# A change to a kernel

A Trainium2 kernel in Tile for eight cores. Each change is traced through the code before it is run; then its result is given, and at the end why.

## The inputs

From the reference program:

~~~python
D_MODEL = 1024
BATCH = 1
SEQ = 1024
DEPTH = 1
POOL_WINDOWS = (2, 4, 8, 16)
POOL_GROUPS = len(POOL_WINDOWS)
POOL_GROUP_DIM = D_MODEL // 8
POOL_WIDTH = POOL_GROUPS * POOL_GROUP_DIM
DN_HEAD_DIM = 128
DN_HEADS = D_MODEL // 128
DN_WIDTH = DN_HEADS * DN_HEAD_DIM
CONV_WIDTH = 4
CHUNK = 64
FFN_HIDDEN = ((8 * D_MODEL // 3) + 127) // 128 * 128
N_SUBLAYERS = 3
RMS_EPS = 1e-6
L2_EPS = 1e-6
MIX_IN_SIZES = (POOL_WIDTH, DN_WIDTH, DN_WIDTH, DN_WIDTH, DN_WIDTH, DN_HEADS, DN_HEADS, D_MODEL, D_MODEL)
MIX_IN_WIDTH = int(sum(MIX_IN_SIZES))
MIX_IN_SPLITS = tuple(int(s) for s in np.cumsum(MIX_IN_SIZES)[:-1])
kernel_name = "hybrid_pool_deltanet_macaron_adaln"
_drawn_inputs = setup_float32
def setup_float32(seed: int = 0) -> dict:
    key = jax.random.key(0)
    ks = jax.random.split(key, 20)
    D, L, F = D_MODEL, DEPTH, FFN_HIDDEN
    def nrm(k, shape, fan_in):
        return jax.random.normal(k, shape, jnp.float32) * fan_in ** -0.5
    x = jax.random.normal(ks[0], (BATCH, SEQ, D), jnp.float32)
    c = jax.random.normal(ks[1], (BATCH, D), jnp.float32)
    ada_w = 0.5 * nrm(ks[2], (L, D, N_SUBLAYERS * 3 * D), D)
    ada_b = 0.01 * jax.random.normal(ks[3], (L, N_SUBLAYERS * 3 * D), jnp.float32)
    norm_g = 1.0 + 0.05 * jax.random.normal(ks[4], (L, N_SUBLAYERS, D), jnp.float32)
    ffn1_w_in = nrm(ks[5], (L, D, 2 * F), D)
    ffn1_w_out = nrm(ks[6], (L, F, D), F)
    ffn2_w_in = nrm(ks[7], (L, D, 2 * F), D)
    ffn2_w_out = nrm(ks[8], (L, F, D), F)
    mix_w_in = nrm(ks[9], (L, D, MIX_IN_WIDTH), D)
    conv_w = nrm(ks[10], (L, CONV_WIDTH, 3 * DN_WIDTH), CONV_WIDTH)
    a_log = jnp.log(jax.random.uniform(ks[11], (L, DN_HEADS), jnp.float32, minval=1.0, maxval=16.0))
    dt = jnp.exp(jax.random.uniform(ks[12], (L, DN_HEADS), jnp.float32,
                                    minval=math.log(1e-3), maxval=math.log(1e-1)))
    dt_bias = dt + jnp.log(-jnp.expm1(-dt))
    dn_norm_g = 1.0 + 0.05 * jax.random.normal(ks[13], (L, DN_HEAD_DIM), jnp.float32)
    pool_w = nrm(ks[14], (L, POOL_GROUPS, POOL_GROUP_DIM, POOL_GROUP_DIM), POOL_GROUP_DIM)
    pool_scale = 1.0 + 0.1 * jax.random.normal(ks[15], (L, POOL_WIDTH), jnp.float32)
    pool_proj = nrm(ks[16], (L, POOL_WIDTH, D), POOL_WIDTH)
    dn_proj = nrm(ks[17], (L, DN_WIDTH, D), DN_WIDTH)
    mix_w_out = nrm(ks[18], (L, D, D), D)
    final_g = 1.0 + 0.05 * jax.random.normal(ks[19], (D,), jnp.float32)
    return {"x": x, "c": c, "ada_w": ada_w, "ada_b": ada_b, "norm_g": norm_g,
            "ffn1_w_in": ffn1_w_in, "ffn1_w_out": ffn1_w_out,
            "ffn2_w_in": ffn2_w_in, "ffn2_w_out": ffn2_w_out,
            "mix_w_in": mix_w_in, "conv_w": conv_w, "a_log": a_log, "dt_bias": dt_bias,
            "dn_norm_g": dn_norm_g, "pool_w": pool_w, "pool_scale": pool_scale,
            "pool_proj": pool_proj, "dn_proj": dn_proj, "mix_w_out": mix_w_out,
            "final_g": final_g}
def setup_float32(seed=0):
    import zlib
    import numpy as np
    out = dict(_drawn_inputs(seed))
    spreads = {}
    factors = {'ada_b': 6.341, 'norm_g': 3.496, 'dn_norm_g': 8.0, 'pool_scale': 3.628}
    for name, (base, spread) in spreads.items():
        noise = np.random.default_rng([zlib.crc32(name.encode()), seed]).standard_normal(out[name].shape)
        drawn = base * np.exp(spread * noise) if base else spread * noise
        out[name] = __import__('jax').numpy.asarray(drawn.astype(out[name].dtype))
    for name, factor in factors.items():
        out[name] = (out[name] * factor).astype(out[name].dtype)
    return out
def setup_inputs():
    return {k: jnp.asarray(v).astype(jnp.bfloat16) for k, v in setup_float32(0).items()}
~~~

## The kernel

This version passes the check below.

~~~python
import numpy as np
import ml_dtypes
from concourse import mybir
import concourse.bass as bass
AF = mybir.ActivationFunctionType
ALU = mybir.AluOpType
BF = mybir.dt.bfloat16
F32 = mybir.dt.float32
AX = mybir.AxisListType
G8 = [list(range(8))]
ALLC = ("core_a", "core_b", "hbm")
T = 1024
D = 1024
TB = 256
NB = T // TB
NT = TB // 128
HS = 352
MT = [(0, 128), (128, 128), (256, 96)]
EPS = 1e-6
def input_shard_spec():
    return {
        "x": (None, None, ALLC),
        "c": (None, ALLC),
        "ada_w": (None, ALLC, None),
        "ffn1_w_out": (None, ALLC, None),
        "ffn2_w_out": (None, ALLC, None),
        "a_log": (None, ALLC),
        "dt_bias": (None, ALLC),
        "pool_proj": (None, None, ALLC),
        "dn_proj": (None, None, ALLC),
        "mix_w_out": (None, None, ALLC),
    }
def _const_bf():
    p = np.arange(128)
    ident = np.eye(128, dtype=np.float32)
    cols = [ident]
    j = p[:, None]
    i = p[None, :]
    for l in range(7):
        m = ((j >> (l + 1)) == (i >> (l + 1))) & (((j >> l) & 1) == 0) & (((i >> l) & 1) == 1)
        cols.append(m.astype(np.float32))
    return np.concatenate(cols, axis=1).astype(ml_dtypes.bfloat16)
def _const_f32():
    p = np.arange(128)
    ident = np.eye(128, dtype=np.float32)
    upper = (p[:, None] <= p[None, :]).astype(np.float32)
    neg = np.where(p[:, None] <= p[None, :], 0.0, -1e30).astype(np.float32)
    return np.concatenate([ident, upper, neg], axis=1)
def _core_table():
    rows = []
    for r in range(8):
        w = 2 ** (1 + r // 2)
        onehot = [1.0 if s == r else 0.0 for s in range(8)]
        cont = [1.0 if w >= 4 else 0.0, 1.0 if w >= 8 else 0.0, 1.0 if w >= 16 else 0.0]
        corr = [w / min(t + 1, w) for t in range(16)]
        rows.append(onehot + cont + [1.0 / w] + corr + [0.0] * 4)
    return np.array(rows, dtype=np.float32)
def kernel(tc, ins, outs):
    nc = tc.nc
    out = outs[0]
    mm = nc.tensor.matmul
    from contextlib import ExitStack
    with ExitStack() as es:
        P1 = es.enter_context(tc.tile_pool(name="const", bufs=1))
        PB = es.enter_context(tc.tile_pool(name="blk", bufs=1))
        PW = es.enter_context(tc.tile_pool(name="work", bufs=2))
        es0 = ExitStack()
        PX = es.enter_context(tc.tile_pool(name="xch", bufs=2))
        P0 = es0.enter_context(tc.tile_pool(name="start", bufs=1))
        PF = es.enter_context(tc.tile_pool(name="pffn", bufs=2, space=bass.MemoryType.PSUM))
        PP = es.enter_context(tc.tile_pool(name="pmix", bufs=2, space=bass.MemoryType.PSUM))
        PS = es.enter_context(tc.tile_pool(name="psml", bufs=2, space=bass.MemoryType.PSUM))
        def ffb():
            return PF.tile([128, 2, 256], F32, name="ffb")
        def ffw():
            return PF.tile([128, 512], F32, name="ffw", tag="ffb")
        def big():
            return PP.tile([128, 512], F32, name="big")
        par = [0]
        def sml():
            return PS.tile([128, 512], F32, name="sml", tag="sml%d" % par[0])
        def smlb():
            return PS.tile([128, 1024], BF, name="smlb", tag="sml%d" % par[0])
        cbf_d = nc.inline_tensor(_const_bf(), name="cbf_d")
        cf_d = nc.inline_tensor(_const_f32(), name="cf_d")
        ct_d = nc.inline_tensor(_core_table(), name="ct_d")
        pid = nc.sync.partition_id()
        MW = TB + 2 * NT
        rows = P0.tile([128, 128], BF, name="rows")
        rows2 = P0.tile([32, 128], BF, name="rows2")
        c1 = P0.tile([1, 128], BF, name="c1")
        idt = P1.tile([128, 128], BF, name="idt")
        cbf = P1.tile([128, 7 * 128], BF, name="cbf")
        cf = P1.tile([128, 3 * 128], F32, name="cf")
        ctab = P1.tile([128, 32], F32, name="ctab")
        adaw = [P0.tile([128, n], BF, name="adaw%d" % i) for i, n in enumerate((2048, 4096))]
        xo = P0.tile([128, 8, 128], BF, name="xo")
        xm = P1.tile([128, NB, MW], BF, name="xm")
        w1i = P1.tile([128, 8, 2, HS], BF, name="w1i")
        w1o = P1.tile([128, 3, 1024], BF, name="w1o", tag="wo")
        w2i = [None]
        w2o = [None]
        wm = P1.tile([128, 8, 834], BF, name="wm")
        dnp = P1.tile([128, 8, 128], BF, name="dnp")
        mxo = P1.tile([128, 8, 128], BF, name="mxo")
        ppj = P0.tile([128, 4, 128], BF, name="ppj")
        plw = P0.tile([128, 4, 128], BF, name="plw")
        fgo = P1.tile([128, 128], BF, name="fgo")
        hsc = P0.tile([128, 2], BF, name="hsc")
        SYNC = mybir.DependencyInfo(mybir.DependencyClass.Sync, mybir.DependencyReason.DATA)
        hist = []
        PACE = 3
        sq_ = nc.sync.dma_start
        aq_ = nc.scalar.dma_start
        def ld(out, in_, **kw):
            d = nc.sync.dma_start(out=out, in_=in_, **kw)
            if len(hist) >= PACE:
                tc.add_manual_dep(d.ins, hist[-PACE].ins.name, SYNC, reason="paced load")
            hist.append(d)
        sq_(out=xo[:], in_=ins["x"][0].rearrange("(p t) n -> p t n", p=128))
        aq_(out=c1[:], in_=ins["c"][:, :])
        d_ada0 = aq_(out=adaw[0][:], in_=ins["ada_w"][0][:, 0:2048])
        sq_(out=idt[:], in_=cbf_d[:, 0:128])
        aq_(out=rows[0:72, :], in_=ins["ada_b"][0].rearrange("(a b) -> a b", b=128))
        aq_(out=rows[72:96, :], in_=ins["norm_g"][0].rearrange("s (a b) -> (s a) b", b=128))
        wv = ins["ffn1_w_in"][0].rearrange("(k p) n -> p k n", p=128)
        sq_(out=w1i[:, :, 0, :], in_=wv[:, :, bass.ds(pid * HS, HS)])
        d_w11 = sq_(out=w1i[:, :, 1, :], in_=wv[:, :, bass.ds(pid * HS + 2816, HS)])
        tc.add_manual_dep(d_w11.ins, d_ada0.ins.name, SYNC, reason="paced load")
        def load_wo(dst, src):
            ld(dst[:, 0:2, :], src[0:256, :].rearrange("(m p) n -> p m n", p=128))
            ld(dst[0:96, 2, :], src[256:352, :])
        def loads():
            load_wo(w1o, ins["ffn1_w_out"][0])
            ld(ctab[:], ct_d[bass.ds(pid, 1), :].partition_broadcast(128))
            ld(adaw[1][:, 0:2048], ins["ada_w"][0][:, 2048:4096])
            ld(adaw[1][:, 2048:4096], ins["ada_w"][0][:, 4096:6144])
            for pt in range(3):
                ld(rows2[pt * 4:pt * 4 + 4, :], ins["conv_w"][0][:, bass.ds(pid * 128 + pt * 1024, 128)])
            ld(rows2[12:13, :], ins["dn_norm_g"][:, :])
            ld(rows2[13:17, :], ins["pool_scale"][0].rearrange("(a b) -> a b", b=128))
            mwv = ins["mix_w_in"][0].rearrange("(k p) n -> p k n", p=128)
            ld(wm[:, :, 768:832], mwv[:, :, bass.ds(pid * 64, 64)])
            ld(wm[:, :, 832:833], mwv[:, :, bass.ds(pid + 4608, 1)], allow_slow_non_contiguous=True)
            ld(wm[:, :, 833:834], mwv[:, :, bass.ds(pid + 4616, 1)], allow_slow_non_contiguous=True)
            for q, off in ((1, 1536), (0, 512), (2, 2560), (3, 3584), (4, 4624), (5, 5648)):
                ld(wm[:, :, q * 128:(q + 1) * 128], mwv[:, :, bass.ds(pid * 128 + off, 128)])
            ld(hsc[:, 0:1], ins["a_log"][0:1, 0:1].partition_broadcast(128))
            ld(hsc[:, 1:2], ins["dt_bias"][0:1, 0:1].partition_broadcast(128))
            ld(cf[:], cf_d[:, :])
            ld(cbf[:], cbf_d[:, 128:1024])
            ld(plw[:], ins["pool_w"][0].rearrange("g c d -> c g d"))
            ld(ppj[:], ins["pool_proj"][0].rearrange("(g d) n -> d g n", d=128))
            ld(dnp[:], ins["dn_proj"][0].rearrange("(k p) n -> p k n", p=128))
            ld(mxo[:], ins["mix_w_out"][0].rearrange("(k p) n -> p k n", p=128))
            ld(fgo[:], ins["final_g"][bass.ds(pid * 128, 128)].unsqueeze(0).partition_broadcast(128))
        ident = idt[:]
        def lmask(l):
            return cbf[:, 128 * l:128 * (l + 1)]
        identf = cf[:, 0:128]
        upperf = cf[:, 128:256]
        negm = cf[:, 256:384]
        onesb = P1.tile([128, 128], BF, name="onesb")
        nc.gpsimd.memset(onesb[:], 1.0)
        nhalf = P1.tile([128, 8], F32, name="nhalf")
        nc.gpsimd.memset(nhalf[:], -0.5)
        onerow = P1.tile([128, TB], BF, name="onerow")
        nc.gpsimd.memset(onerow[:], 1.0)
        S = P1.tile([128, 128], BF, name="S")
        nc.gpsimd.memset(S[:], 0.0)
        qkvr = P1.tile([128, 3, T + 4], BF, name="qkvr")
        nc.gpsimd.memset(qkvr[:, :, 0:4], 0.0)
        xpT = P1.tile([66, T + 16], F32, name="xpT")
        nc.gpsimd.memset(xpT[:, 0:16], 0.0)
        def rsq(dst, src):
            nc.gpsimd.tensor_tensor(dst, src, nhalf[:, 0:src.shape[-1]], ALU.pow)
        strm = [None]
        def exchange(dst, src, kind, pat, st=None):
            with tc.collective(replica_groups=G8, shared_outs=[dst], sems=1, stream=strm[0]) as cc:
                (recv,) = cc.sems
                inc = cc.remote_dma_broadcast_einops(dst, src, remote_sem=recv, **{kind: pat})
                cc.wait_inc(recv, inc, acquire=[dst])
                return cc.last_trigger
        evc = [0]
        def evac(dst, src):
            evc[0] += 1
            if evc[0] % 2:
                nc.vector.tensor_copy(dst, src)
            else:
                nc.scalar.activation(dst, src, AF.Copy)
        def silu2(dst, psrc, th):
            nc.scalar.activation(th, psrc, AF.Tanh, scale=0.5)
            nc.vector.scalar_tensor_tensor(dst, th, 1.0, psrc, ALU.add, ALU.mult)
        def send_x(msg, pq, tag):
            sqo = PW.tile([128, TB], BF, name="sqo")
            nc.vector.tensor_tensor(sqo[:], msg[:, 0:TB], msg[:, 0:TB], ALU.mult)
            for tt in range(NT):
                mm(pq[:, tt:tt + 1], lhsT=sqo[:, tt * 128:(tt + 1) * 128], rhs=onesb[:, 0:1], start=True, stop=True)
            nc.vector.tensor_copy(msg[:, TB:MW].bitcast(F32), pq[:, 0:NT])
            xa = (pl[0] if tag == "xb" else PX).tile([128, 8, MW], BF, name=tag, bufs=3 if tag == "xs" else 2)
            exchange(xa[:].bitcast(F32), msg.bitcast(F32), "repeat", "R p f -> S p R f")
            return xa
        pl = [None]
        def rowbcast(vec, idm):
            pb = sml()
            for tt in range(NT):
                mm(pb[:, tt * 128:(tt + 1) * 128], lhsT=vec[:, tt:tt + 1].broadcast_to([128, 128]), rhs=idm, start=True, stop=True)
            return pb
        def norm_mod(xa):
            st = PW.tile([128, NT], F32, name="st")
            sb_ = PW.tile([128, NT], BF, name="stb")
            nc.vector.tensor_reduce(st[:], xa[:, :, TB:MW].bitcast(F32).rearrange("p r t -> p t r"), AX.X, ALU.add)
            nc.gpsimd.tensor_scalar(st[:], st[:], 1.0 / D, EPS, ALU.mult, ALU.add)
            rsq(sb_[:], st[:])
            pb = rowbcast(sb_, ident)
            rb = PW.tile([128, TB], BF, name="rb")
            nc.scalar.activation(rb[:], pb[:, 0:TB], AF.Copy)
            for k4 in range(2):
                ks_ = slice(k4 * 4, k4 * 4 + 4)
                nc.vector.tensor_tensor(xa[:, ks_, 0:TB], xa[:, ks_, 0:TB], rb[:].unsqueeze(1).broadcast_to([128, 4, TB]), ALU.mult)
            return xa
        pxo = PF.tile([128, 8, 128], BF, name="pxo", tag="ffb")
        for t in range(8):
            nc.tensor.transpose(pxo[:, t, :], xo[:, t, :], ident)
        pxv = pxo[:].rearrange("n t (b p) -> n b p t", b=NB)
        xs = []
        for b in range(NB):
            dst = xm[:, b, 0:TB].rearrange("n (p t) -> n p t", t=8)
            evac(dst, pxv[:, b])
        def stage_x(b):
            pq = big()
            xs.append(send_x(xm[:, b, :], pq, "xs"))
            yield
        csil = P1.tile([128, 1], BF, name="csil")
        cth = P0.tile([128, 1], F32, name="cth")
        csf = P0.tile([128, 1], F32, name="csf")
        pc = smlb()
        nc.tensor.transpose(pc[:, 0:1], c1[:], ident[0:1, 0:1])
        silu2(csf[:], pc[:, 0:1], cth[:])
        nc.vector.tensor_scalar(csil[:], csf[:], 0.5, None, ALU.mult)
        def ada_part(aw, lo, hi, nm):
            n = hi - lo
            pa = ffw()
            for j in range(n):
                mm(pa[:, j:j + 1], lhsT=aw[:, j * 128:(j + 1) * 128], rhs=csil[:], start=True, stop=True)
            am = P1.tile([128, n], F32, name="am" + nm)
            nc.vector.tensor_copy(am[:], pa[:, 0:n])
            ar = P1.tile([128, 8, n], F32, name="ar" + nm)
            trig = exchange(ar[:], am[:], "repeat", "R p f -> S p R f")
            return ar, trig
        rowsT = P1.tile([128, 96], F32, name="rowsT")
        mod = P1.tile([128, 72], F32, name="mod")
        gA = P1.tile([128, 3, 8], F32, name="gA")
        def ada_fin(ar, lo, hi):
            nc.vector.tensor_reduce(mod[:, lo:hi], ar[:].rearrange("p r c -> p c r"), AX.X, ALU.add)
            nc.vector.tensor_add(mod[:, lo:hi], mod[:, lo:hi], rowsT[:, lo:hi])
        def mk_gA(s):
            nc.vector.scalar_tensor_tensor(gA[:, s, :], mod[:, s * 24 + 8:s * 24 + 16], 1.0, rowsT[:, 72 + 8 * s:80 + 8 * s], ALU.add, ALU.mult)
        strm[0] = "ada"
        ar0, trig0 = ada_part(adaw[0], 0, 16, "0")
        hist.extend([trig0] * PACE)
        loads()
        prw = smlb()
        nc.tensor.transpose(prw[:, 0:96], rows[0:96, :], ident[0:96, 0:96])
        nc.vector.tensor_copy(rowsT[:], prw[:, 0:96])
        for b in range(3):
            strm[0] = "blk%d" % b
            next(stage_x(b))
        hg = P1.tile([128, 3], F32, name="hg")
        tmp8 = P1.tile([128, 8], F32, name="tmp8")
        shb = P1.tile([128, 3, 8], BF, name="shb")
        dg = P1.tile([128, 2, 128], BF, name="dg")
        def own_gate(s):
            nc.vector.tensor_mul(tmp8[:], mod[:, s * 24 + 16:s * 24 + 24], ctab[:, 0:8])
            nc.vector.tensor_reduce(hg[:, s:s + 1], tmp8[:], AX.X, ALU.add)
            nc.vector.tensor_scalar(hg[:, s:s + 1], hg[:, s:s + 1], 0.5 if s == 1 else 0.25, None, ALU.mult)
        def fold(w, n, s, eng):
            nc.vector.tensor_copy(shb[:, s, :], mod[:, s * 24:s * 24 + 8])
            br = P1.tile([128, n], BF, name="brow%d" % s, tag="brow%d" % (s % 2))
            nc.gpsimd.memset(br[:], 0.0)
            h_ = n // 2
            pb0, pb1 = ffw(), ffw()
            for k in range(8):
                for c0, pb in ((0, pb0), (h_, pb1)):
                    mm(pb[0:1, 0:h_], lhsT=shb[:, s, k:k + 1], rhs=w[:, k, c0:c0 + h_], start=(k == 0), stop=(k == 7))
                eng.tensor_scalar(w[:, k, :], w[:, k, :], gA[:, s, k:k + 1], 0.0, ALU.mult, ALU.add)
            nc.scalar.activation(br[0:1, 0:h_], pb0[0:1, 0:h_], AF.Copy)
            nc.scalar.activation(br[0:1, h_:n], pb1[0:1, 0:h_], AF.Copy)
            return br
        hs = {}
        def run_norm(b):
            strm[0], par[0] = "blk%d" % b, b % 2
            hs[b] = norm_mod(xs[b])
        run_norm(0)
        strm[0] = "ada"
        ada_fin(ar0, 0, 16)
        mk_gA(0)
        brows = [None] * 3
        brows[0] = fold(w1i[:].rearrange("p k u n -> p k (u n)"), 2 * HS, 0, nc.vector)
        r2T = P1.tile([128, 18], F32, name="r2T")
        cdiag = P1.tile([128, 12, 128], BF, name="cdiag")
        wcomb = P1.tile([64, 8, 128], BF, name="wcomb")
        nalog = P1.tile([128, 1], F32, name="nalog")
        dtb = P1.tile([128, 1], F32, name="dtb")
        dng = r2T[:, 17:18]
        def setup_steps():
            ar1, _ = ada_part(adaw[1], 16, 48, "1")
            aw2 = P0.tile([128, 4096], BF, name="adaw2", tag="adaw1")
            ld(aw2[:, 0:3072], ins["ada_w"][0][:, 6144:9216])
            yield
            ada_fin(ar1, 16, 48)
            mk_gA(1)
            own_gate(0)
            own_gate(1)
            nc.vector.tensor_scalar(dg[:, 0, :], ident, hg[:, 0:1], None, ALU.mult)
            yield
            nc.scalar.activation(nalog[:], hsc[:, 0:1], AF.Exp)
            nc.vector.tensor_scalar(nalog[:], nalog[:], -1.0, None, ALU.mult)
            nc.vector.tensor_copy(dtb[:], hsc[:, 1:2])
            pr2 = smlb()
            nc.tensor.transpose(pr2[:, 0:17], rows2[0:17, :], ident[0:17, 0:17])
            nc.vector.tensor_copy(r2T[:, 0:17], pr2[:, 0:17])
            nc.vector.tensor_scalar(dng, r2T[:, 12:13], 0.5, None, ALU.mult)
            for j in (4, 5, 6, 7, 0, 1, 2, 3, 8, 9, 10, 11):
                nc.gpsimd.tensor_scalar(cdiag[:, j, :], ident, r2T[:, j:j + 1], 0.0, ALU.mult, ALU.add)
            yield
            brows[1] = fold(wm[:], 834, 1, nc.vector)
            yield
            ar2, _ = ada_part(aw2, 48, 72, "2")
            yield
            for g in range(4):
                nc.vector.tensor_scalar(ppj[:, g, :], ppj[:, g, :], r2T[:, 13 + g:14 + g], None, ALU.mult)
            pwT = P0.tile([128, 4, 128], BF, name="pwT")
            ppw = smlb()
            for g in range(4):
                nc.tensor.transpose(ppw[:, g * 128:(g + 1) * 128], plw[:, g, :], ident)
            nc.vector.tensor_copy(pwT[:].rearrange("p g n -> p (g n)"), ppw[:, 0:512])
            for g2 in range(2):
                pwc = sml()
                for q in range(4):
                    r = g2 * 4 + q
                    mm(pwc[0:64, q * 128:(q + 1) * 128], lhsT=pwT[:, r // 2, (r % 2) * 64:(r % 2) * 64 + 64], rhs=ppj[:, r // 2, :], start=True, stop=True)
                nc.vector.tensor_copy(wcomb[:, g2 * 4:g2 * 4 + 4, :].rearrange("p g n -> p (g n)"), pwc[0:64, :])
            es0.close()
            pl[0] = es.enter_context(tc.tile_pool(name="late", bufs=2, reuse_waits="tile"))
            yield
            w2i[0] = P1.tile([128, 8, 2, HS], BF, name="w2i", tag="w1i")
            w2v = ins["ffn2_w_in"][0].rearrange("(k p) n -> p k n", p=128)
            ld(w2i[0][:, :, 0, :], w2v[:, :, bass.ds(pid * HS, HS)])
            ld(w2i[0][:, :, 1, :], w2v[:, :, bass.ds(pid * HS + 2816, HS)])
            w2o[0] = P1.tile([128, 3, 1024], BF, name="w2o", tag="wo")
            load_wo(w2o[0], ins["ffn2_w_out"][0])
            yield
            ada_fin(ar2, 48, 72)
            mk_gA(2)
            own_gate(2)
            nc.vector.tensor_scalar(dg[:, 1, :], ident, hg[:, 2:3], None, ALU.mult)
            brows[2] = fold(w2i[0][:].rearrange("p k u n -> p k (u n)"), 2 * HS, 2, nc.vector)
            yield
        def ffn_hidden(h, wi, brow):
            act = PW.tile([128, 3, TB], BF, name="act")
            for m, (m0, mn) in enumerate(MT):
                p = ffb()
                for u in range(2):
                    for k in range(8):
                        mm(p[0:mn, u, 0:TB], lhsT=wi[:, k, u, m0:m0 + mn], rhs=h[:, k, 0:TB], start=(k == 0), stop=False)
                    mm(p[0:mn, u, 0:TB], lhsT=brow[:, u * HS + m0:u * HS + m0 + mn], rhs=onerow[:], start=False, stop=True)
                sg = PW.tile([128, TB], F32, name="sg")
                silu2(sg[0:mn, :], p[0:mn, 0, 0:TB], sg[0:mn, :])
                nc.vector.tensor_tensor(act[0:mn, m, :], sg[0:mn, :], p[0:mn, 1, 0:TB], ALU.mult)
                yield
            return act
        def ffn_out(act, wo):
            ai = PW.tile([128, 8, TB], BF, name="a2i")
            for s2 in range(4):
                po = ffb()
                for u in range(2):
                    s_ = s2 * 2 + u
                    for m, (m0, mn) in enumerate(MT):
                        mm(po[:, u, 0:TB], lhsT=wo[0:mn, m, s_ * 128:(s_ + 1) * 128], rhs=act[0:mn, m, :], start=(m == 0), stop=(m == 2))
                if s2 == 1:
                    nc.vector.tensor_copy(ai[:, s2 * 2:s2 * 2 + 2, :], po[:])
                else:
                    nc.scalar.activation(ai[:, s2 * 2:s2 * 2 + 2, :], po[:], AF.Copy)
                if s2 == 1:
                    yield
            ao = PW.tile([128, 8, TB], BF, name="a2o")
            exchange(ao[:], ai[:], "rearrange", "R p S f -> S p R f")
            return ao
        BX, DX, MX, MX1 = {}, {}, {}, {}
        S_state = [S]
        ra, rb_ = {}, {}
        def stage_b1(b):
            t0 = b * TB
            P_ = "%d" % (b % 2)
            x1, xa = ra[b]
            h = norm_mod(xa)
            yield
            bm = brows[1]
            PL = pl[0]
            def proj(c0, rows_):
                p = big()
                for k in range(8):
                    mm(p[0:rows_, 0:TB], lhsT=wm[:, k, c0:c0 + rows_], rhs=h[:, k, 0:TB], start=(k == 0), stop=False)
                mm(p[0:rows_, 0:TB], lhsT=bm[:, c0:c0 + rows_], rhs=onerow[:], start=False, stop=True)
                return p
            px = proj(768, 66)
            nc.vector.tensor_copy(xpT[:, 16 + t0:16 + t0 + TB], px[0:66, 0:TB])
            yield
            pba = sml()
            for tt in range(NT):
                nc.tensor.transpose(pba[:, 2 * tt:2 * tt + 2], xpT[64:66, 16 + t0 + tt * 128:16 + t0 + (tt + 1) * 128], identf[64:66, 64:66])
            sc = PW.tile([128, 16, NT], F32, name="sc", bufs=4)
            pbv = pba[:, 0:2 * NT].rearrange("p (t c) -> p c t", c=2)
            BETA, AX_, SP, GG, RK, RQ, BR, BRR, IRK, EG, EKD, NEK, KD, TMP, QSC, NGC = range(16)
            nc.scalar.activation(sc[:, BETA, :], pbv[:, 0, :], AF.Tanh, scale=0.5)
            nc.vector.tensor_scalar(sc[:, BETA, :], sc[:, BETA, :], 1.0, 0.5, ALU.add, ALU.mult)
            nc.vector.tensor_scalar(sc[:, AX_, :], pbv[:, 1, :], dtb[:, 0:1], None, ALU.add)
            nc.vector.scalar_tensor_tensor(sc[:, TMP, :], sc[:, AX_, :], -1.0, sc[:, AX_, :], ALU.mult, ALU.max)
            nc.scalar.activation(sc[:, SP, :], sc[:, TMP, :], AF.Exp, scale=-1.0)
            hy = PW.tile([128, 4, NT], F32, name="hy")
            nc.vector.tensor_scalar(hy[:, 0, :], sc[:, SP, :], -0.306853, 1.0, ALU.mult, ALU.add)
            nc.vector.tensor_mul(hy[:, 0, :], hy[:, 0, :], sc[:, SP, :])
            for _ in range(2):
                nc.scalar.activation(hy[:, 1, :], hy[:, 0, :], AF.Exp)
                nc.vector.scalar_tensor_tensor(hy[:, 2, :], sc[:, SP, :], 1.0, hy[:, 1, :], ALU.add, ALU.add)
                nc.vector.reciprocal(hy[:, 2, :], hy[:, 2, :])
                nc.vector.scalar_tensor_tensor(hy[:, 3, :], sc[:, SP, :], 1.0, hy[:, 1, :], ALU.add, ALU.subtract)
                nc.vector.tensor_mul(hy[:, 3, :], hy[:, 3, :], hy[:, 2, :])
                nc.vector.scalar_tensor_tensor(hy[:, 0, :], hy[:, 3, :], 2.0, hy[:, 0, :], ALU.mult, ALU.add)
            nc.vector.tensor_copy(sc[:, SP, :], hy[:, 0, :])
            nc.vector.scalar_tensor_tensor(sc[:, SP, :], sc[:, AX_, :], 0.0, sc[:, SP, :], ALU.max, ALU.add)
            nc.vector.tensor_scalar(sc[:, GG, :], sc[:, SP, :], nalog[:, 0:1], None, ALU.mult)
            for q in (1, 0, 2):
                p = proj(q * 128, 128)
                dst = qkvr[:, q, 4 + t0:4 + t0 + TB]
                nc.scalar.activation(dst, p[:, 0:TB], AF.Copy)
                yield
            pR = sml()
            for tt in range(NT):
                mm(pR[:, tt * 128:(tt + 1) * 128], lhsT=sc[:, GG, tt:tt + 1].broadcast_to([128, 128]), rhs=upperf, start=True, stop=True)
            pG = sml()
            mm(pG[:, 0:NT], lhsT=upperf, rhs=sc[:, GG, :], start=True, stop=True)
            nc.vector.tensor_copy(sc[:, NGC, :], pG[:, 0:NT])
            rlast = PW.tile([128, NT], F32, name="rlast")
            nc.vector.tensor_copy(rlast[:], pR[:, 0:TB].rearrange("p (t c) -> p t c", c=128)[:, :, 127])
            nc.vector.tensor_sub(sc[:, EKD, :], rlast[:], sc[:, NGC, :])
            dT = PW.tile([128, TB], F32, name="dT")
            for tt in range(NT):
                nc.vector.scalar_tensor_tensor(dT[:, tt * 128:(tt + 1) * 128], pR[:, tt * 128:(tt + 1) * 128], sc[:, NGC, tt:tt + 1], negm, ALU.subtract, ALU.min)
            DT = PW.tile([128, TB], BF, name="DT")
            eR = PW.tile([128, TB], BF, name="eR")
            eL = PW.tile([128, NT], F32, name="eL", bufs=4)
            nc.scalar.activation(DT[:], dT[:], AF.Exp)
            nc.scalar.activation(eR[:], pR[:, 0:TB], AF.Exp)
            nc.scalar.activation(eL[:], rlast[:], AF.Exp)
            nc.scalar.activation(sc[:, EG, :], sc[:, NGC, :], AF.Exp)
            nc.scalar.activation(sc[:, EKD, :], sc[:, EKD, :], AF.Exp)
            cv = []
            for q in (1, 0, 2):
                p = big()
                for j in range(4):
                    o = t0 + 1 + j
                    mm(p[:, 0:TB], lhsT=cdiag[:, q * 4 + j, :], rhs=qkvr[:, q, o:o + TB], start=(j == 0), stop=(j == 3))
                c_ = PW.tile([128, TB], BF, name="cv%d" % q)
                th = PW.tile([128, TB], F32, name="th")
                silu2(c_[:], p[:, 0:TB], th[:])
                cv.append(c_)
                yield
            ks, qs, vs = cv
            pn = sml()
            for w_, src in ((0, ks), (1, qs)):
                s2 = PW.tile([128, TB], BF, name="s2" + P_)
                nc.vector.tensor_tensor(s2[:], src[:], src[:], ALU.mult)
                for tt in range(NT):
                    mm(pn[:, w_ * NT + tt:w_ * NT + tt + 1], lhsT=s2[:, tt * 128:(tt + 1) * 128], rhs=onesb[:, 0:1], start=True, stop=True)
            n2 = PW.tile([128, 2, NT], F32, name="n2")
            n2f = n2[:].rearrange("p a b -> p (a b)")
            nc.vector.tensor_scalar(n2f, pn[:, 0:2 * NT], 0.25, EPS, ALU.mult, ALU.add)
            rkq = sc[:, RK:RQ + 1, :].rearrange("p a b -> p (a b)")
            rsq(rkq, n2f)
            nc.vector.tensor_mul(sc[:, IRK, :], n2[:, 0, :], sc[:, RK, :])
            nc.vector.tensor_scalar(rkq, rkq, 0.5, None, ALU.mult)
            nc.vector.tensor_mul(sc[:, BR, :], sc[:, BETA, :], sc[:, RK, :])
            nc.vector.tensor_mul(sc[:, BRR, :], sc[:, BR, :], sc[:, RK, :])
            nc.vector.tensor_scalar(sc[:, NEK, :], sc[:, EG, :], -1.0, None, ALU.mult)
            nc.vector.tensor_mul(sc[:, KD, :], sc[:, EKD, :], sc[:, RK, :])
            pz = proj(384, 128)
            zs = PW.tile([128, TB], BF, name="zs", bufs=4)
            th = PW.tile([128, TB], F32, name="th")
            silu2(zs[:], pz[:, 0:TB], th[:])
            yield
            pk = smlb()
            for tt in range(NT):
                nc.tensor.transpose(pk[:, tt * 128:(tt + 1) * 128], ks[:, tt * 128:(tt + 1) * 128], ident)
            pv = smlb()
            for tt in range(NT):
                nc.tensor.transpose(pv[:, tt * 128:(tt + 1) * 128], vs[:, tt * 128:(tt + 1) * 128], ident)
            neK = PW.tile([128, NT, 128], BF, name="neK", bufs=4)
            kdN = PW.tile([128, NT, 128], BF, name="kdN", bufs=4)
            vN = PW.tile([128, NT, 128], BF, name="vN", bufs=4)
            for tt in range(NT):
                sl = slice(tt * 128, (tt + 1) * 128)
                nc.scalar.activation(neK[:, tt, :], pk[:, sl], AF.Copy, scale=sc[:, NEK, tt:tt + 1])
                nc.vector.tensor_scalar(kdN[:, tt, :], pk[:, sl], sc[:, KD, tt:tt + 1], None, ALU.mult)
                nc.vector.tensor_scalar(vN[:, tt, :], pv[:, sl], sc[:, IRK, tt:tt + 1], None, ALU.mult)
            tgs = []
            pg = proj(512, 128)
            tg = PW.tile([128, TB], BF, name="tg4")
            nc.scalar.activation(tg[:], pg[:, 0:TB], AF.Tanh, scale=0.5)
            tgs.append(tg)
            yield
            qd = PW.tile([128, TB], BF, name="qd", bufs=4)
            nc.vector.tensor_tensor(qd[:], qs[:], eR[:], ALU.mult)
            pKK = sml()
            for tt in range(NT):
                sl = slice(tt * 128, (tt + 1) * 128)
                mm(pKK[:, sl], lhsT=ks[:, sl], rhs=ks[:, sl], start=True, stop=True)
            pKQ = sml()
            for tt in range(NT):
                sl = slice(tt * 128, (tt + 1) * 128)
                mm(pKQ[:, sl], lhsT=ks[:, sl], rhs=qs[:, sl], start=True, stop=True)
            Bm = PW.tile([128, NT, 128], BF, name="Bm", bufs=4)
            KQ = PW.tile([128, NT, 128], BF, name="KQ", bufs=4)
            for tt in range(NT):
                sl = slice(tt * 128, (tt + 1) * 128)
                nc.vector.scalar_tensor_tensor(Bm[:, tt, :], pKK[:, sl], sc[:, BRR, tt:tt + 1], DT[:, sl], ALU.mult, ALU.mult)
                nc.vector.scalar_tensor_tensor(KQ[:, tt, :], pKQ[:, sl], sc[:, RK, tt:tt + 1], DT[:, sl], ALU.mult, ALU.mult)
            xw = 16 + TB
            base = xpT[0:64, t0:t0 + xw]
            pa = PB.tile([64, 16 + TB], F32, name="pa")
            pb_ = PB.tile([64, 16 + TB], F32, name="pb_")
            nc.gpsimd.tensor_tensor(pa[:, 1:xw], base[:, 1:xw], base[:, 0:xw - 1], ALU.add)
            nc.vector.scalar_tensor_tensor(pb_[:, 3:xw], pa[:, 1:xw - 2], ctab[0:64, 8:9], pa[:, 3:xw], ALU.mult, ALU.add)
            nc.vector.scalar_tensor_tensor(pa[:, 7:xw], pb_[:, 3:xw - 4], ctab[0:64, 9:10], pb_[:, 7:xw], ALU.mult, ALU.add)
            nc.vector.scalar_tensor_tensor(pb_[:, 15:xw], pa[:, 7:xw - 8], ctab[0:64, 10:11], pa[:, 15:xw], ALU.mult, ALU.add)
            if b == 0:
                nc.gpsimd.tensor_mul(pb_[:, 16:32], pb_[:, 16:32], ctab[0:64, 12:28])
            pld = PW.tile([64, TB], BF, name="pld")
            nc.vector.scalar_tensor_tensor(pld[:], pb_[:, 16:xw], ctab[0:64, 11:12], base[:, 16:xw], ALU.mult, ALU.subtract)
            pall = PX.tile([64, 8, TB], BF, name="pall")
            exchange(pall[:], pld[:], "repeat", "R p f -> S p R f")
            pg = proj(640, 128)
            tg = PW.tile([128, TB], BF, name="tg5", bufs=4)
            nc.scalar.activation(tg[:], pg[:, 0:TB], AF.Tanh, scale=0.5)
            tgs.append(tg)
            BX[b] = (sc, Bm, KQ, neK, kdN, vN, qd, zs, tgs, eL, pall, x1)
            yield
        def stage_d(b):
            P_ = "%d" % (b % 2)
            t0 = b * TB
            PL = pl[0]
            BETA, AX_, SP, GG, RK, RQ, BR, BRR, IRK, EG, EKD, NEK, KD, TMP, QSC, NGC = range(16)
            sc, Bm, KQ, neK, kdN, vN, qd, zs, tgs, eL, pall, x1 = BX[b]
            def maskd(l, eng):
                ml = PW.tile([128, NT, 128], BF, name="ml" + P_, bufs=3)
                eng.tensor_tensor(ml[:], Bm[:], lmask(l).unsqueeze(1).broadcast_to([128, NT, 128]), ALU.mult)
                return ml
            m0_ = maskd(0, nc.vector)
            XY = PW.tile([128, 2, NT, 128], BF, name="XY%d" % b)
            nc.vector.tensor_tensor(XY[:, 0], ident.unsqueeze(1).broadcast_to([128, NT, 128]), m0_[:], ALU.subtract)
            pX = smlb()
            for tt in range(NT):
                nc.tensor.transpose(pX[:, tt * 128:(tt + 1) * 128], XY[:, 0, tt, :], ident)
            nc.scalar.activation(XY[:, 1].rearrange("p a b -> p (a b)"), pX[:, 0:TB], AF.Copy)
            yield
            for l in range(1, 7):
                ml = maskd(l, nc.gpsimd)
                pQ = sml()
                for tt in range(NT):
                    mm(pQ[:, tt * 128:(tt + 1) * 128], lhsT=ml[:, tt, :], rhs=XY[:, 1, tt, :], start=True, stop=True)
                Q = PW.tile([128, NT, 128], BF, name="Q%d" % b, bufs=1)
                nw = 2 if l < 6 else 1
                pXY = sml()
                nc.vector.tensor_tensor(Q[:], ident.unsqueeze(1).broadcast_to([128, NT, 128]), pQ[:, 0:TB].rearrange("p (a b) -> p a b", b=128), ALU.subtract)
                nmm = nw * NT
                for i_ in range(nmm):
                    tt = i_ % NT
                    l_, r_ = (Q[:, tt, :], XY[:, 0, tt, :]) if i_ < NT else (XY[:, 0, tt, :], Q[:, tt, :])
                    mm(pXY[:, i_ * 128:(i_ + 1) * 128], lhsT=l_, rhs=r_, start=True, stop=True)
                XYn = PW.tile([128, 2, NT, 128], BF, name="XY%d" % b)
                nc.vector.tensor_copy(XYn[:, 0].rearrange("p a b -> p (a b)"), pXY[:, 0:TB])
                if l < 6:
                    nc.scalar.activation(XYn[:, 1].rearrange("p a b -> p (a b)"), pXY[:, TB:2 * TB], AF.Copy)
                XY = XYn
                yield
            Y = XY[:, 0]
            pW = sml()
            for tt in range(NT):
                mm(pW[:, tt * 128:(tt + 1) * 128], lhsT=neK[:, tt, :], rhs=Y[:, tt, :], start=True, stop=True)
            WT = PW.tile([128, NT, 128], BF, name="WT")
            evac(WT[:].rearrange("p a b -> p (a b)"), pW[:, 0:TB])
            yield
            pO = sml()
            Scur = S_state[0]
            for tt in range(NT):
                sl = slice(tt * 128, (tt + 1) * 128)
                pv_ = sml()
                mm(pv_[:, 0:128], lhsT=Y[:, tt, :], rhs=vN[:, tt, :], start=True, stop=False)
                mm(pv_[:, 0:128], lhsT=WT[:, tt, :], rhs=Scur[:], start=False, stop=True)
                vn = PW.tile([128, 128], BF, name="vn" + P_)
                nc.vector.tensor_scalar(vn[:], pv_[:, 0:128], sc[:, BR, tt:tt + 1], None, ALU.mult)
                pS = sml()
                mm(pS[:, 0:128], lhsT=kdN[:, tt, :], rhs=vn[:], start=True, stop=True)
                mm(pO[:, sl], lhsT=Scur[:], rhs=qd[:, sl], start=True, stop=False)
                mm(pO[:, sl], lhsT=vn[:], rhs=KQ[:, tt, :], start=False, stop=True)
                Sn = PW.tile([128, 128], BF, name="Sn" + P_)
                nc.vector.scalar_tensor_tensor(Sn[:], Scur[:], eL[:, tt:tt + 1], pS[:, 0:128], ALU.mult, ALU.add)
                Scur = Sn
                S_state[0] = Scur
                yield
            so = PW.tile([128, TB], BF, name="so")
            nc.scalar.activation(so[:], pO[:, 0:TB], AF.Square)
            pm = sml()
            for tt in range(NT):
                mm(pm[:, tt:tt + 1], lhsT=so[:, tt * 128:(tt + 1) * 128], rhs=onesb[:, 0:1], start=True, stop=True)
            fo = PW.tile([128, NT], F32, name="fo")
            nc.vector.tensor_scalar(sc[:, QSC, :], sc[:, RQ, :], 128.0 ** -0.5, None, ALU.mult)
            nc.vector.tensor_mul(sc[:, TMP, :], sc[:, QSC, :], sc[:, QSC, :])
            nc.vector.tensor_mul(fo[:], sc[:, TMP, :], pm[:, 0:NT])
            nc.gpsimd.tensor_scalar(fo[:], fo[:], 1.0 / 128, EPS, ALU.mult, ALU.add)
            rsq(fo[:], fo[:])
            nc.vector.tensor_mul(fo[:], fo[:], sc[:, QSC, :])
            og = PW.tile([128, TB], BF, name="og")
            nc.vector.scalar_tensor_tensor(og[:], pO[:, 0:TB], dng, zs[:], ALU.mult, ALU.mult)
            pf = rowbcast(fo, identf)
            ogm = PW.tile([128, TB], BF, name="ogm")
            nc.vector.tensor_tensor(ogm[:], og[:], pf[:, 0:TB], ALU.mult)
            oall = PL.tile([128, 8, TB], BF, name="oall")
            exchange(oall[:], ogm[:], "repeat", "R p f -> S p R f")
            DX[b] = oall
            yield
        def stage_y(b):
            tgs, pall = BX[b][8], BX[b][10]
            ya = big()
            for r in range(8):
                mm(ya[:, 0:TB], lhsT=wcomb[:, r, :], rhs=pall[:, r, :], start=(r == 0), stop=(r == 7))
            m1 = PW.tile([128, TB], BF, name="m1", bufs=4)
            nc.vector.scalar_tensor_tensor(m1[:], tgs[0][:], 1.0, ya[:, 0:TB], ALU.add, ALU.mult)
            MX1[b] = m1
            yield
        def stage_m(b):
            PL = pl[0]
            tgs, x1, oall, m1 = BX[b][8], BX[b][11], DX[b], MX1[b]
            yb = big()
            for r in range(8):
                mm(yb[:, 0:TB], lhsT=dnp[:, r, :], rhs=oall[:, r, :], start=(r == 0), stop=(r == 7))
            m2 = PW.tile([128, TB], BF, name="m2")
            nc.vector.scalar_tensor_tensor(m2[:], tgs[1][:], 1.0, yb[:, 0:TB], ALU.add, ALU.mult)
            mg = PW.tile([128, TB], BF, name="mg")
            nc.vector.tensor_add(mg[:], m1[:], m2[:])
            mall = PL.tile([128, 8, TB], BF, name="mall", bufs=2)
            exchange(mall[:], mg[:], "repeat", "R p f -> S p R f")
            MX[b] = mall
            yield
        def stage_x2(b):
            x1, mall = BX[b][11], MX[b]
            px2 = big()
            for r in range(8):
                mm(px2[:, 0:TB], lhsT=mxo[:, r, :], rhs=mall[:, r, :], start=(r == 0), stop=(r == 7))
            x2 = PW.tile([128, MW], BF, name="x2", bufs=3)
            nc.vector.scalar_tensor_tensor(x2[:, 0:TB], px2[:, 0:TB], hg[:, 1:2], x1[:, 0:TB], ALU.mult, ALU.add)
            rb_[b] = (x2, send_x(x2[:], px2[:, TB:TB + NT], "xb"))
            yield
        def stage_a1(b):
            t0 = b * TB
            if b not in hs:
                hs[b] = norm_mod(xs[b])
                yield
            act = yield from ffn_hidden(hs[b], w1i, brows[0])
            if b + 3 < NB:
                strm[0] = "blk%d" % (b + 3)
                next(stage_x(b + 3))
                strm[0] = "blk%d" % b
            A1X[b] = yield from ffn_out(act, w1o)
        A1X = {}
        def stage_a2(b):
            t0 = b * TB
            ao = A1X[b]
            px1 = big()
            for r in range(8):
                mm(px1[:, 0:TB], lhsT=dg[:, 0, :], rhs=ao[:, r, :], start=(r == 0), stop=False)
            mm(px1[:, 0:TB], lhsT=ident, rhs=xm[:, b, 0:TB], start=False, stop=True)
            x1 = PW.tile([128, MW], BF, name="x1", bufs=4)
            evac(x1[:, 0:TB], px1[:, 0:TB])
            ra[b] = (x1, send_x(x1[:], px1[:, TB:TB + NT], "xa"))
            yield
        def stage_c1(b):
            x2, xa2 = rb_[b]
            t0 = b * TB
            h3 = norm_mod(xa2)
            yield
            act = yield from ffn_hidden(h3, w2i[0], brows[2])
            C1X[b] = yield from ffn_out(act, w2o[0])
        C1X, C2X = {}, {}
        def stage_c2(b):
            x2 = rb_[b][0]
            ao = C1X[b]
            py = big()
            for tt in range(NT):
                sl = slice(tt * 128, (tt + 1) * 128)
                for r in range(8):
                    mm(py[:, sl], lhsT=ao[:, r, sl], rhs=dg[:, 1, :], start=(r == 0), stop=False)
                mm(py[:, sl], lhsT=x2[:, sl], rhs=ident, start=False, stop=True)
            ym = PW.tile([128, MW], BF, name="ym")
            nc.vector.tensor_tensor(ym[:, 0:TB].rearrange("p (t d) -> p t d", d=128), py[:, 0:TB].rearrange("p (t d) -> p t d", d=128), fgo[:].unsqueeze(1).broadcast_to([128, NT, 128]), ALU.mult)
            jk = PW.tile([128, 128], BF, name="jk")
            yss = ym[:, TB:MW].bitcast(F32)
            for tt in range(NT):
                nc.scalar.activation(jk[:], py[:, tt * 128:(tt + 1) * 128], AF.Square, accum_out=yss[:, tt:tt + 1])
            yall = pl[0].tile([128, 8, MW], BF, name="yall", bufs=2)
            exchange(yall[:].bitcast(F32), ym[:].bitcast(F32), "repeat", "R p f -> S p R f")
            C2X[b] = yall
            yield
        def stage_c3(b):
            t0 = b * TB
            yall = C2X[b]
            st = PW.tile([128, NT], F32, name="st")
            nc.vector.tensor_reduce(st[:], yall[:, :, TB:MW].bitcast(F32).rearrange("p r t -> p t r"), AX.X, ALU.add)
            nc.gpsimd.tensor_scalar(st[:], st[:], 1.0 / D, EPS, ALU.mult, ALU.add)
            rsq(st[:], st[:])
            for tt in range(NT):
                fo_ = yall[:, :, tt * 128:(tt + 1) * 128]
                nc.vector.tensor_scalar(fo_, fo_, st[:, tt:tt + 1], None, ALU.mult)
                nc.sync.dma_start(out=out[0, t0 + tt * 128:t0 + (tt + 1) * 128, :].rearrange("p (r d) -> p r d", d=128), in_=fo_)
            yield
        sgen = setup_steps()
        def stage_n(b):
            hs[b] = norm_mod(xs[b])
            yield
        STG = {"n": stage_n, "a": stage_a1, "A": stage_a2, "b": stage_b1, "d": stage_d, "m": stage_m, "y": stage_y, "x": stage_x2, "c": stage_c1, "C": stage_c2, "F": stage_c3}
        WIN = 4
        ENG = (mybir.EngineType.PE, mybir.EngineType.Activation, mybir.EngineType.DVE)
        marks = []
        seen = [len(nc.cur_bb.bb.instructions)]
        last = {}
        def bounded(fn):
            with ExitStack() as st_:
                if len(marks) >= WIN:
                    for ins_ in marks[-WIN].values():
                        st_.enter_context(tc.issue_after(ins_))
                r_ = fn()
            tr = nc.cur_bb.bb.instructions
            for k_ in range(seen[0], len(tr)):
                if tr[k_].engine in ENG:
                    last[tr[k_].engine] = tr[k_]
            seen[0] = len(tr)
            marks.append(dict(last))
            return r_
        gens = {"s": sgen}
        def steps(names):
            for o in names.split():
                o, _, lim = o.partition(":")
                lim = int(lim) if lim else 10 ** 6
                if o == "s":
                    lim = 1
                    strm_, par_ = "ada", 1
                else:
                    b = int(o[1])
                    strm_, par_ = "blk%d" % b, b % 2
                    if o not in gens:
                        gens[o] = STG[o[0]](b)
                for _ in range(lim):
                    strm[0], par[0] = strm_, par_
                    if bounded(lambda: next(gens[o], 0)) == 0:
                        break
                    yield
        def run(g, n=10 ** 6):
            for _ in range(n):
                if next(g, 0) == 0:
                    return False
            return True
        def weave(d0, d1, fill, per):
            g0, g1, gf = steps(d0), steps(d1), steps(fill)
            i = 0
            live = True
            while live:
                live = next(g0, 0) != 0
                if i >= 2:
                    live = (next(g1, 0) != 0) or live
                i += 1
                run(gf, per)
            run(gf)
        run(steps("n1 a0:1 n2 a0:1 s a0:1 a1:1 a0:2 a1:2 s n3 a1:2 A0 a2:3 s a2:2 A1 a3:3 b0:1 s a3:2 s b0:5 A2 b0 b1:1 s s b1:5 y0 A3 b1 b2:6 y1 b2 b3:6 y2 b3 y3"))
        dgen = [steps("d%d:7" % b) for b in range(NB)]
        for _ in range(7):
            for g in dgen:
                run(g, 1)
        run(steps("d0:1 d1:1 d0:2 d0 d1:2 d2:1 d1 d2:2 m0 d3:1 s d2 d3:2 m1 d3 x0 m2 x1 m3 c0:1 c0 x2 c1:1 C0 c1 x3 c2:1 C1 F0 c2 c3:1 F1 c3 C2 F2 C3 F3"))
~~~

## The check

Each version is built for the chip and then run in the instruction-level simulator with its race detector on. The run must end, and the outputs must be finite and agree with the reference within bounds. A version can fail by a data race, a semaphore race, a deadlock, NaN or inf, wrong values, a read of memory that it has not written, or a refusal by the build. The simulator fills memory that was never written with NaN and refuses most reads of bytes that still belong to an earlier tile. Tile gives a tile its slot at its first write; tiles of one tag take their slots in the order in which the code first writes them, while other ready work may be reordered; a deadlock over slots is found when the kernel is built.

## Change 1, to the kernel above

~~~diff
--- before.py
+++ after.py
@@ -197,7 +197,7 @@
             for tt in range(NT):
                 mm(pq[:, tt:tt + 1], lhsT=sqo[:, tt * 128:(tt + 1) * 128], rhs=onesb[:, 0:1], start=True, stop=True)
             nc.vector.tensor_copy(msg[:, TB:MW].bitcast(F32), pq[:, 0:NT])
-            xa = (pl[0] if tag == "xb" else PX).tile([128, 8, MW], BF, name=tag, bufs=3 if tag == "xs" else 2)
+            xa = PX.tile([128, 8, MW], BF, name=tag, bufs=3)
             exchange(xa[:].bitcast(F32), msg.bitcast(F32), "repeat", "R p f -> S p R f")
             return xa
         pl = [None]
@@ -658,9 +658,9 @@
             px2 = big()
             for r in range(8):
                 mm(px2[:, 0:TB], lhsT=mxo[:, r, :], rhs=mall[:, r, :], start=(r == 0), stop=(r == 7))
-            x2 = PW.tile([128, MW], BF, name="x2", bufs=3)
+            x2 = PW.tile([128, MW], BF, name="x2", bufs=4)
             nc.vector.scalar_tensor_tensor(x2[:, 0:TB], px2[:, 0:TB], hg[:, 1:2], x1[:, 0:TB], ALU.mult, ALU.add)
-            rb_[b] = (x2, send_x(x2[:], px2[:, TB:TB + NT], "xb"))
+            rb_[b] = (x2, send_x(x2[:], px2[:, TB:TB + NT], "xs"))
             yield
         def stage_a1(b):
             t0 = b * TB
@@ -781,9 +781,9 @@
                 i += 1
                 run(gf, per)
             run(gf)
-        run(steps("n1 a0:1 n2 a0:1 s a0:1 a1:1 a0:2 a1:2 s n3 a1:2 A0 a2:3 s a2:2 A1 a3:3 b0:1 s a3:2 s b0:5 A2 b0 b1:1 s s b1:5 y0 A3 b1 b2:6 y1 b2 b3:6 y2 b3 y3"))
+        run(steps("n1 a0:1 n2 a0:1 s a0:1 a1:1 a0:2 a1:2 s n3 a1:2 A0 a2:3 s a2:2 A1 a3:3 b0:1 s a3:2 s b0:4 b0:1 b1:1 b0:1 b1:1 A2 b0:1 b1:1 b0:1 b1:1 s b0:1 b1:1 b0 s b1:1 b2:1 y0 b1:1 b2:1 A3 b1:1 b2:1 b1:1 b2:1 b1:1 b2:1 b1 b2:1 b3:1 y1 b2:1 b3:1 b2:1 b3:1 b2:1 b3:1 b2:1 b3:1 b2 y2 b3 y3"))
         dgen = [steps("d%d:7" % b) for b in range(NB)]
         for _ in range(7):
             for g in dgen:
                 run(g, 1)
-        run(steps("d0:1 d1:1 d0:2 d0 d1:2 d2:1 d1 d2:2 m0 d3:1 s d2 d3:2 m1 d3 x0 m2 x1 m3 c0:1 c0 x2 c1:1 C0 c1 x3 c2:1 C1 F0 c2 c3:1 F1 c3 C2 F2 C3 F3"))
+        run(steps("d0:1 d1:1 d0:2 d0 d1:2 d2:1 d1 d2:2 m0 d3:1 s d2 d3:2 m1 d3 x0 m2 x1 m3 c0:1 x2 c0:1 c1:1 c0 x3 c1:3 c2:1 c1 C0 c2:3 c3:1 c2 F0 C1 c3 F1 C2 F2 C3 F3"))
~~~

### Trace

1. Hunks in order.
 - `send_x`: `xa = PX.tile(..., name=tag, bufs=3)`. Tag "xa" grows from 2 to 3 slots; the later exchange leaves the `late` pool for PX.
 - `stage_x2`: tile `x2` goes from 3 to 4 slots, and its `send_x` tag changes from "xb" to "xs".
 - First schedule string: b0/b1, b1/b2 and b2/b3 are interleaved segment by segment; A2, A3, s and y move.
 - Second string: x2, x3 come earlier among the c segments; C0, F0, C1 move.

2. Space. One exchange tile is 8*260*2 = 4160 B per partition.
 - PX gains 4160 and `x2` gains 544 (520 padded to a multiple of 32); `late` loses 2*4160 = 8320.
 - Approximate sums after the change: P1 64,668; PB 2,176; PW 83,536; PX 12,480+12,480+8,192 = 33,152.
 - `late` is oall 8,192 + mall 8,192 + yall 8,320 = 24,704, while P0, which it replaces, is about 18.3 K.
 - The total is about 208,236 B against the roughly 212,992 B the Trainium skill gives as usable in its SBUF page. The old total was 3,616 B larger, so space shrinks.

3. Slots of "xs". First writes run xs0, xs1, xs2 (startup), xs3 (inside `stage_a1(0)`), then xb0..xb3.
 - With three slots: xs3 needs xs0 released, xb0 needs xs1, xb1 needs xs2, xb2 needs xs3, xb3 needs xb0.
 - Are the first three free? All `ffn_hidden(hs[b], w1i, ...)` reads end with `a3:2` in the first string, before x0.
 - Is xb0 free before xb3? The order is `c0:1 x2 c0:1 c1:1 c0 x3`. Segments of c are norm, three hidden, one in `ffn_out`, end; the bare `c0` finishes every read of `h3`. x3 follows, so no cycle arises.

4. Remote writes into a reused slot: could a peer write xb0 while this core still reads xs1?
 - `exchange` names `shared_outs=[dst]` and `acquire=[dst]`, and the tile is new, so its slot release goes with the collective.
 - The collective's internals are not printed. xs3 over xs0 already crosses streams blk0 and blk3 in this way, and xb0 over xs1 adds no other kind of access.

5. Tag "xa", three slots. xa0, xa1, xa2 are written at A0, A1, A2; xa3 at A3 needs xa0.
 - Stage b has 11 segments: norm; px; three q; three conv (the first with the decay block); z and norms; tg4; tail.
 - b0: 1, then 4 gives 5; two more before A2 gives 7; two more give 9; one after s gives 10; bare `b0` finishes. A3 comes later, so xa0 is free.
 - A2 precedes `b2:1`, and A3 precedes `b3:1`, so `ra[b]` exists.

6. Two-slot work tiles under the interleave. Can b0 and b1 hold more than two of `DT`, `eR` or `cv*`?
 - b1 reaches segment 5 before bare `b0`, and its segment 6 comes after. b2 makes segments 1–5 beside b1's 6–10, then its 6 after bare `b1`; b3 follows likewise after `b2`. Only one block at a time is in segments 6–11.
 - `tg4`: b2's in segment 10 needs b0's, freed by y0 (earlier); b3's needs b1's, freed by y1 (earlier).
 - `pall`: b2's needs y0, b3's needs y1; both precede.

7. PSUM. `big`, `sml` and `smlb` tiles in b are consumed before the next yield, so nothing is held across the interleave. `par[0]` is set again before each segment.

8. xpT and qkvr. b1 writes xpT columns 272–527; b0's pooling reads 0–271. b1's pooling reads 256–527, all written. `qkvr[:, q, o:o+TB]` for b1 starts at 257 and reaches back to b0's columns, written in b0's q segments. Disjointness and order hold.

9. Setup steps. The s order is 1 ada, 2 gates, 3 cdiag, 4 fold of wm, 5 ada, 6 wcomb and pool swap, 7 w2i, 8 fold.
 - s4 precedes b0's second segment, which reads `brows[1]`. s6 precedes y0, which reads `wcomb`. s7 follows a3's end, so `w1i` is free. `pl[0]` is set before d uses it; `stage_x2` no longer needs it.

10. Tail. `x2`: four tiles now live, since x3 precedes C0; `bufs=4` covers them.
 - `a2o`: c2's needs C0, traced before bare `c2`; c3's needs C1, traced before `c3`.
 - `act`: c1's hidden starts after c0 ended, c2's after c1, c3's after c2.
 - `yall`: C2's needs F0, and C3's needs F1; both precede. `mall` and `oall` orders are untouched.

11. `issue_after` edges always go from an earlier mark to later code, so the new order makes no backward edge.

12. Forecast: the riskiest new access is xb3 written over xb0's slot. It is closed by `c0` standing before `x3` with all of `h3`'s reads traced; the `x2` and `xa` slot increases match the new order. A pass is expected, with the residual risk in the unprinted collective handling.

Verdict before the run: it passes the check (chance of passing: 88 in 100).

### Result

The version passed the check.

## Why change 1 passed

A near version deadlocked:

~~~text
concourse.bass_interp.DeadlockException: Deadlock detected!
Tile x2_2925 (needed by I-2926, InstTensorScalarPtr from kernel.py::662) is waiting for a slot of tag 'x2' (without tag= or offset=, a tile's tag is its name) of pool 'work' (bufs=3); all of that tag's slots are held by x2_2694, x2_2733, x2_2784.
Tile a2o_3201 (needed by I-3202, InstRemoteDMABroadcastHostgenTriggerAnt from kernel.py::179) is waiting for a slot of tag 'a2o' (without tag= or offset=, a tile's tag is its name) of pool 'work' (bufs=2); all of that tag's slots are held by a2o_2911, a2o_3052.
If the tiles on a line above must be live at the same time, raise bufs= for their tag or give some of them another tag.
[cut]
~~~

From that version to this one:

~~~diff
--- before.py
+++ after.py
@@ -659,5 +659,5 @@
             for r in range(8):
                 mm(px2[:, 0:TB], lhsT=mxo[:, r, :], rhs=mall[:, r, :], start=(r == 0), stop=(r == 7))
-            x2 = PW.tile([128, MW], BF, name="x2", bufs=3)
+            x2 = PW.tile([128, MW], BF, name="x2", bufs=4)
             nc.vector.scalar_tensor_tensor(x2[:, 0:TB], px2[:, 0:TB], hg[:, 1:2], x1[:, 0:TB], ALU.mult, ALU.add)
             rb_[b] = (x2, send_x(x2[:], px2[:, TB:TB + NT], "xs"))
~~~

The easiest place to break was the order `c0 x3 c1:3 c2:1 c1 C0`. x3 writes a fourth `x2` tile before C0, and C0 holds the last reads of the first one (`lhsT=x2[:, sl]` in `stage_c2`). `PW.tile([128, MW], BF, name="x2", bufs=4)` gives all four blocks their own slot.

The near version differs only there, with `bufs=3`. Its message says x2_2925 waits while x2_2694, x2_2733 and x2_2784 hold every slot; these are likely the tiles of x3 and of x0, x1 and x2. C0 could have freed a slot, but `issue_after(ins_)` uses `marks[-WIN]` with `WIN = 4`, and C0 comes more than four steps after x3. Its PE work is therefore queued behind x3's matmuls in `send_x`, which need the unwritten tile. That closes the cycle (likely; the message names waiting tiles, not these edges). a2o_3201, likely of c2, waits on a2o_2911 and a2o_3052; C0 reads the first of these, so it follows.

The rule, from the code and the message: a slot's releasing reads must not be ordered behind the write that waits for it. The kernel before the change was safe with three because its string had `C0 c1 x3`.

On a chip. No chip run of this version is shown, and a pass in the simulator leaves that open.

The trace in hindsight. The forecast was right. Step 10 decided it: "four tiles now live, since x3 precedes C0". Recounted: x0 to x3 all precede C0, so four slots. The segment counts of steps 5 and 6 also hold: b0 reaches 5, 7, 9 and 10 before bare `b0`.

One detail of step 3 is misplaced: n3 has already made `hs[3]`, so the three segments of `a3:3` hold all of a3's `ffn_hidden` reads and `a3:2` runs only `ffn_out`; the reads end earlier than the step says, so its conclusion stands. Step 11 is incomplete: forward edges alone form no cycle, but a forward edge together with a slot wait can, as the near version likely shows. Step 12 ranked `xb3` first, while the run that failed did so over `x2`. Step 4 rested on left-out collective internals; the result settles that doubt for the checker: the exchange into the reused slot passed with the race detector on.

To carry over. When a stage that writes a new tile moves ahead of the stage that last reads the oldest tile of that tag, count the live tiles against `bufs=`, and check whether windowed issue edges queue the releasing reads behind the waiting write.
